# A change to a kernel

A Trainium2 kernel in Tile. Each change is traced through the code before it is run; then its result is given, and at the end why.

## The inputs

From the reference program:

~~~python
D_MODEL = 1024
BATCH = 1
SEQ = 1024
DEPTH = 2
F32 = jnp.float32
N_MIXERS = 4
GRID_W = 64
MEM_LEN = 256
NORM_EPS = 1e-6
ATT_HEADS = 16
ATT_KV_HEADS = 4
ATT_HEAD_DIM = D_MODEL // ATT_HEADS
ATT_Q_W = ATT_HEADS * ATT_HEAD_DIM
ATT_KV_W = ATT_KV_HEADS * ATT_HEAD_DIM
ROPE_THETA = 10000.0
WINDOW = 128
ATT_BLOCK = 128
NA_ROWS_MAX = 8
NA_COLS = 16
NA_QCOLS = 16
NA_KCOLS = NA_QCOLS + NA_COLS
X_HEADS = 4
X_HEAD_DIM = 128
X_W = X_HEADS * X_HEAD_DIM
HG_KEY_DIM = 128
HG_HEADS = D_MODEL // HG_KEY_DIM
HG_VAL_DIM = D_MODEL // HG_HEADS
HG_W = HG_HEADS * HG_KEY_DIM
HG_CHUNK = 16
SSM_INNER = 2 * D_MODEL
SSM_HEAD_DIM = 64
SSM_HEADS = SSM_INNER // SSM_HEAD_DIM
SSM_GROUPS = 8
SSM_HEADS_PER_GROUP = SSM_HEADS // SSM_GROUPS
SSM_STATE = 128
SSM_CONV = 5
SSM_CHUNK = 64
SSM_CONV_DIM = SSM_INNER + 2 * SSM_GROUPS * SSM_STATE
D_FF = 2816
FFN_CONV = 3
A_IN_W = ATT_Q_W + 2 * ATT_KV_W + X_W
B_IN_W = 5 * HG_W + X_W
D_IN_W = ATT_Q_W + 2 * ATT_KV_W + X_W
~~~

The reference program's inputs, by name, type and shape:

~~~text
x: float32 [1, 1024, 1024]
mem: float32 [1, 256, 1024]
norm_g: float32 [2, 4, 1024]
mem_norm_g: float32 [1024]
w_mem_kv: float32 [2, 1024, 1024]
a_w_in: float32 [1, 1024, 2048]
a_sink: float32 [1, 16]
a_w_out: float32 [1, 1536, 1024]
b_w_in: float32 [1, 1024, 5632]
b_lb_logits: float32 [2, 2, 1024]
b_norm_g: float32 [1, 1024]
b_w_out: float32 [1, 1536, 1024]
c_w_in: float32 [0, 1024, 6720]
c_conv_w: float32 [0, 5, 4096]
c_conv_b: float32 [0, 4096]
c_dt_bias: float32 [0, 2, 32]
c_a_log: float32 [0, 2, 32]
c_d: float32 [0, 32]
c_norm_g: float32 [0, 2048]
c_w_out: float32 [0, 2560, 1024]
d_w_in: float32 [0, 1024, 2048]
d_rpb: float32 [0, 16, 15, 31]
d_w_out: float32 [0, 1536, 1024]
ffn_w_in: float32 [2, 1024, 5632]
ffn_conv_w: float32 [2, 3, 2816]
ffn_conv_b: float32 [2, 2816]
ffn_w_out: float32 [2, 2816, 1024]
~~~

## The kernel

This version passes the check below. Parts that the changes do not touch are left out, as marked.

~~~python
import numpy as np
import concourse.bass as bass
import concourse.tile as tile
from concourse import mybir
F32 = mybir.dt.float32
F32R = mybir.dt.float32r
BF16 = mybir.dt.bfloat16
U8 = mybir.dt.uint8
AF = mybir.ActivationFunctionType
ALU = mybir.AluOpType
AX = mybir.AxisListType
PSUM = bass.MemoryType.PSUM
DRAM = bass.MemoryType.DRAM
P = 128
T = 1024
D = 1024
NT = T // P
KT = D // P
NF = 22
EPS = 1e-6
XSCALE = float(np.float32(128.0 ** -0.5))
NEG = -1e30
RING = 5
STAGE = 2
def build(tc, A, out, stop_after=None, dbg=None):
    nc = tc.nc
    act, dve, pool, pe = nc.scalar, nc.vector, nc.gpsimd, nc.tensor
    bc = lambda ap, shape: ap.to_broadcast(shape)
    dram = tc.alloc_tile_pool(name="dram", bufs=1, space=DRAM)
    oT = [dram.tile([12, P, T], F32, name=f"oT{l}") for l in range(2)]
    h1d = [dram.tile([T, D], F32, name=f"h1d{l}") for l in range(2)]
    h2d = dram.tile([T, D], F32, name="h2d")
    cp = tc.alloc_tile_pool(name="const", bufs=1)
    stg = tc.alloc_tile_pool(name="stage", bufs=STAGE)
    ring = tc.alloc_tile_pool(name="ring", bufs=RING)
    up = tc.alloc_tile_pool(name="uT", bufs=1)
    ident = cp.tile([P, P], F32, name="ident")
    nc.sync.dma_start(ident, A["ident"])
    nhalf = cp.tile([P, 8], F32, name="nhalf")
    pool.memset(nhalf, -0.5)
    uh = up.tile([P, KT, T], F32R, name="uh")
    ul = up.tile([P, KT, T], F32R, name="ul")
    def wunit(src, n=1024):
        st = stg.tile([P, 1024], F32, tag="st", name="st")
        h = ring.tile([P, 1024], F32R, tag="wh", name="wh")
        l = ring.tile([P, 1024], F32R, tag="wl", name="wl")
        nc.sync.dma_start(st[:, :n], src)
        act.copy(h[:, :n], st[:, :n])
        dve.tensor_tensor(l[:, :n], st[:, :n], h[:, :n].bitcast(F32), op=ALU.subtract)
        return h, l
    def mm3(o, ah, al, bh, bl, first, last):
        pe.matmul(o, ah, bh, start=first, stop=False)
        pe.matmul(o, ah, bl, start=False, stop=False)
        pe.matmul(o, al, bh, start=False, stop=last)
    def split(h, l, src):
        act.copy(h, src)
        dve.tensor_tensor(l, src, h.bitcast(F32), op=ALU.subtract)
    def rstd_of(pl, ss, n, count, tag):
        ms = pl.tile([P, n], F32, tag=tag + "ms", name=tag + "ms")
        dve.tensor_scalar(ms, ss, 1.0 / count, EPS, op0=ALU.mult, op1=ALU.add)
        rs = pl.tile([P, n], F32, tag=tag + "rs", name=tag + "rs")
        pool.tensor_tensor(rs, ms, nhalf[:, :n], op=ALU.pow)
        return rs
    def sumsq(pl, src, ss, tag="junk"):
        j = pl.tile([P, 1024], BF16, tag=tag, bufs=1, name=tag)
        n = src.shape[-1]
        act.activation(j[:, :n], src, AF.Square, accum_out=ss)
    def grow(pl, src_row, name):
        g = pl.tile([P, D], F32, tag=name, bufs=1, name=name)
        nc.sync.dma_start(g, src_row.to_broadcast([P, D]))
        return g
    def norm_T(pl, pst, src, g, dh, dl, t, tag="n"):
        ss = pl.tile([P, 1], F32, tag=tag + "ss", name=tag + "ss")
        sumsq(pl, src, ss)
        rs = rstd_of(pl, ss, 1, D, tag)
        u = pl.tile([P, D], F32, tag=tag + "u", name=tag + "u")
        dve.scalar_tensor_tensor(u, src, rs[:, 0:1], g, op0=ALU.mult, op1=ALU.mult)
        for b in range(2):
            ps = pst.tile([P, 4, P], F32, tag="pt", name="pt")
            for k in range(4):
                pe.transpose(ps[:, k, :], u[:, (4 * b + k) * P:(4 * b + k + 1) * P], ident)
            split(dh[:, 4 * b:4 * b + 4, t * P:(t + 1) * P],
                  dl[:, 4 * b:4 * b + 4, t * P:(t + 1) * P], ps)
    def memory_kv(l, kp, tp, pst, psb):
        mh = tp.tile([P, KT, 256], F32R, bufs=1, name="mh")
        ml = tp.tile([P, KT, 256], F32R, bufs=1, name="ml")
        g = grow(tp, A["mem_norm_g"], "gm")
        for t in range(2):
            mt = tp.tile([P, D], F32, tag="x", bufs=3, name="memt")
            nc.sync.dma_start(mt, A["mem"][t * P:(t + 1) * P, :])
            norm_T(tp, pst, mt, g, mh, ml, t)
        kmh = kp.tile([P, 4, 256], F32R, name="kmh")
        kml = kp.tile([P, 4, 256], F32R, name="kml")
        vmh = kp.tile([P, 2, 512], F32R, name="vmh")
        vml = kp.tile([P, 2, 512], F32R, name="vml")
        for h in range(4):
            wh, wl = wunit(A["wmk"][l, h])
            ps = psb.tile([P, 512], F32, tag="pb", name="pb")
            for k in range(KT):
                c = slice(k * P, (k + 1) * P)
                mm3(ps[:, :256], wh[:, c], wl[:, c], mh[:, k, :], ml[:, k, :], k == 0, k == KT - 1)
            split(kmh[:, h, :], kml[:, h, :], ps[:, :256])
        pv = [psb.tile([P, 512], F32, tag="pb", name="pb") for _ in range(2)]
        for u in range(4):
            wh, wl = wunit(A["wmv"][l, u])
            for i in range(2):
                k = 2 * u + i
                c = slice(i * 512, (i + 1) * 512)
                for t in range(2):
                    m = slice(t * P, (t + 1) * P)
                    mm3(pv[t], mh[:, k, m], ml[:, k, m], wh[:, c], wl[:, c], k == 0, k == KT - 1)
        for t in range(2):
            split(vmh[:, t, :], vml[:, t, :], pv[t])
        return kmh, kml, vmh, vml
    def cross(l, kv, wp, pst, psb):
        kmh, kml, vmh, vml = kv
        for h in range(4):
            wh, wl = wunit(A["wxq"][l, h])
            for b in range(2):
                ps = psb.tile([P, 512], F32, tag="pb", name="pb")
                for k in range(KT):
                    c = slice(k * P, (k + 1) * P)
                    m = slice(b * 512, (b + 1) * 512)
                    mm3(ps, wh[:, c], wl[:, c], uh[:, k, m], ul[:, k, m], k == 0, k == KT - 1)
                xh = wp.tile([P, 512], F32R, tag="xh", name="xh")
                xl = wp.tile([P, 512], F32R, tag="xl", name="xl")
                split(xh, xl, ps)
                pt = [wp.tile([P, 4, 256], F32, tag="xp", name="xp")]
                sums = wp.tile([P, 4], F32, tag="xsum", name="xsum")
                nm = wp.tile([P, 4], F32, tag="xnm", name="xnm")
                rd = wp.tile([P, 4], F32, tag="xrd", name="xrd")
                for i in range(2):
                    s = psb.tile([P, 2, 256], F32, tag="pb", name="pb")
                    for j in range(2):
                        m = slice((2 * i + j) * P, (2 * i + j + 1) * P)
                        mm3(s[:, j, :], xh[:, m], xl[:, m], kmh[:, h, :], kml[:, h, :], True, True)
                    e = slice(2 * i, 2 * i + 2)
                    dve.reduce_max(nm[:, e], s, axis=AX.X)
                    dve.tensor_scalar_mul(nm[:, e], nm[:, e], -XSCALE)
                    for j in range(2):
                        q = 2 * i + j
                        act.activation(pt[0][:, q, :], s[:, j, :], AF.Exp, bias=nm[:, q:q + 1],
                                       scale=XSCALE, accum_out=sums[:, q:q + 1])
                dve.reciprocal(rd, sums)
                for q in range(4):
                    pool.tensor_scalar_mul(pt[0][:, q, :], pt[0][:, q, :], rd[:, q:q + 1])
                po = psb.tile([P, 512], F32, tag="pb", name="pb")
                for m in range(2):
                    tp = pst.tile([P, 4, P], F32, tag="pt", name="pt")
                    for q in range(4):
                        pe.transpose(tp[:, q, :], pt[0][:, q, m * P:(m + 1) * P], ident)
                    ph = wp.tile([P, 512], F32R, tag="xph", name="xph")
                    pl = wp.tile([P, 512], F32R, tag="xpl", name="xpl")
                    split(ph, pl, tp.rearrange("p a b -> p (a b)"))
                    hd = slice(h * P, (h + 1) * P)
                    mm3(po, vmh[:, m, hd], vml[:, m, hd], ph, pl, m == 0, m == 1)
                ot = wp.tile([P, 512], F32, tag="xo", name="xo")
                act.copy(ot, po)
                nc.sync.dma_start(oT[l][8 + h, :, b * 512:(b + 1) * 512], ot)
    def window():
        ap_ = tc.alloc_tile_pool(name="attn", bufs=2, reuse_waits="tile")
        psp = tc.alloc_tile_pool(name="aps", bufs=1, space=PSUM, reuse_waits="tile")
        cos = ap_.tile([P, NT, 32], F32, bufs=1, name="cos")
        sin = ap_.tile([P, NT, 2, 32], F32, bufs=1, name="sin")
        wmask = ap_.tile([P, 384], F32, bufs=1, name="wmask")
        sk = ap_.tile([P, 16], F32, bufs=1, name="sk")
        sk8 = ap_.tile([P, 16], F32, bufs=1, name="sk8")
        nc.sync.dma_start(cos, A["cos"])
        nc.sync.dma_start(sin, A["sin"])
        nc.sync.dma_start(wmask, A["wmask"])
        nc.sync.dma_start(sk, A["a_sink"].to_broadcast([P, 16]))
        dve.tensor_scalar_mul(sk8, sk, 8.0)
        c4 = lambda ap: ap.rearrange("p (h a c) -> p h a c", a=2, c=32)
        def proj(g):
            us = [wunit(A["wqkv"][g, u], 768) for u in range(4)]
            qs = [ap_.tile([P, T], F32R, tag="qs", bufs=6, name="qs") for _ in range(4)]
            kh = ap_.tile([P, T], F32R, tag="kh", name="kh")
            kl = ap_.tile([P, T], F32R, tag="kl", name="kl")
            v = ap_.tile([P, NT, P], F32R, tag="v", name="v")
            for b in range(2):
                tps = None
                rqs = []
                for tt in range(4):
                    t = 4 * b + tt
                    ps = psp.tile([P, 384], F32, tag="pj", bufs=2, name="pj")
                    for k in range(KT):
                        wh, wl = us[k // 2]
                        c = slice((k % 2) * 384, (k % 2 + 1) * 384)
                        m = slice(t * P, (t + 1) * P)
                        mm3(ps, uh[:, k, m], ul[:, k, m], wh[:, c], wl[:, c], k == 0, k == KT - 1)
                    t1 = ap_.tile([P, 320], F32, tag="t1", name="t1")
                    t2 = ap_.tile([P, 320], F32, tag="t2", name="t2")
                    rq = ap_.tile([P, 384], F32, tag="rq", bufs=5, name="rq")
                    cb = bc(cos[:, t, :].unsqueeze(1).unsqueeze(1), [P, 5, 2, 32])
                    sb = bc(sin[:, t, :, :].unsqueeze(1), [P, 5, 2, 32])
                    dve.tensor_tensor(c4(t1), c4(ps[:, :320]), cb, op=ALU.mult)
                    dve.tensor_tensor(c4(t2), c4(ps[:, :320])[:, :, ::-1, :], sb, op=ALU.mult)
                    pool.tensor_tensor(rq[:, :320], t1, t2, op=ALU.add)
                    pool.tensor_tensor(rq[:, 320:], t1[:, 256:], t2[:, 256:], op=ALU.add)
                    act.copy(v[:, t, :64], ps[:, 320:])
                    dve.tensor_tensor(v[:, t, 64:], ps[:, 320:], v[:, t, :64].bitcast(F32), op=ALU.subtract)
                    rqs.append(rq)
                hs = slice(b * 512, (b + 1) * 512)
                for w in range(3):
                    tp = psp.tile([P, 4, P], F32, tag="pt", bufs=2, name="pt")
                    for tt in range(4):
                        pe.transpose(tp[:, tt, :], rqs[tt][:, w * P:(w + 1) * P], ident)
                    tp = tp.rearrange("p a b -> p (a b)")
                    if w == 2:
                        split(kh[:, hs], kl[:, hs], tp)
                    else:
                        lo, hi = slice(0, 64), slice(64, 128)
                        q0, q1 = qs[2 * w], qs[2 * w + 1]
                        act.copy(q0[lo, hs], tp[lo])
                        dve.tensor_tensor(q0[hi, hs], tp[lo], q0[lo, hs].bitcast(F32), op=ALU.subtract)
                        act.copy(q1[hi, hs], tp[hi])
                        dve.tensor_tensor(q1[lo, hs], tp[hi], q1[hi, hs].bitcast(F32), op=ALU.subtract)
            return qs, kh, kl, v
        def attend(g, qkv):
            qs, kh, kl, v = qkv
            for b in range(2):
                o = ap_.tile([64, 4, 512], F32, tag="o", bufs=1, name="o")
                for nn in range(4):
                    n = 4 * b + nn
                    lo, hi = max(n - 1, 0), min(n + 2, NT)
                    w = (hi - lo) * P
                    mo = (lo - (n - 1)) * P
                    sm = ap_.tile([P, 4, 384], F32, tag="sm", name="sm")
                    st = {x: ap_.tile([P, 4], F32, tag=x, name=x) for x in ("mx", "nm", "es", "su", "rd")}
                    for j in range(4):
                        s = psp.tile([P, 384], F32, tag="ps", bufs=2, name="ps")
                        m = slice(n * P, (n + 1) * P)
                        pe.matmul(s[:, :w], qs[j][:, m], kh[:, lo * P:hi * P], start=True, stop=False)
                        pe.matmul(s[:, :w], qs[j][:, m], kl[:, lo * P:hi * P], start=False, stop=True)
                        hd = 4 * g + j
                        dve.tensor_tensor_reduce(out=sm[:, j, :w], in0=s[:, :w], in1=wmask[:, mo:mo + w],
                                                 scale=1.0, scalar=sk8[:, hd:hd + 1], op0=ALU.add, op1=ALU.max,
                                                 accum_out=st["mx"][:, j:j + 1])
                    dve.tensor_scalar_mul(st["nm"], st["mx"], -0.125)
                    dve.tensor_tensor(st["es"], sk[:, 4 * g:4 * g + 4], st["nm"], op=ALU.add)
                    act.activation(st["es"], st["es"], AF.Exp)
                    for j in range(4):
                        act.activation(sm[:, j, :w], sm[:, j, :w], AF.Exp, bias=st["nm"][:, j:j + 1], scale=0.125,
                                       accum_out=st["su"][:, j:j + 1])
                    dve.tensor_tensor(st["su"], st["su"], st["es"], op=ALU.add)
                    dve.reciprocal(st["rd"], st["su"])
                    for j in range(4):
                        pool.tensor_scalar_mul(sm[:, j, :w], sm[:, j, :w], st["rd"][:, j:j + 1])
                    po = psp.tile([P, 4, P], F32, tag="po", bufs=2, name="po")
                    for c in range(hi - lo):
                        tp = psp.tile([P, 4, P], F32, tag="pt", bufs=2, name="pt")
                        for j in range(4):
                            pe.transpose(tp[:, j, :], sm[:, j, c * P:(c + 1) * P], ident)
                        ph = ap_.tile([P, 4, P], F32R, tag="ph", bufs=2, name="ph")
                        pl = ap_.tile([P, 4, P], F32R, tag="pl", bufs=2, name="pl")
                        split(ph, pl, tp)
                        pe.matmul(po, v[:, lo + c, :], ph, start=c == 0, stop=False)
                        pe.matmul(po, v[:, lo + c, :], pl, start=False, stop=c == hi - lo - 1)
                    ov = o[:, :, nn * P:(nn + 1) * P]
                    act.copy(ov, po[64:])
                    dve.tensor_tensor(ov, po[:64], ov, op=ALU.add)
                for hp in range(2):
                    nc.sync.dma_start(
                        oT[0][2 * g:2 * g + 2, hp * 64:(hp + 1) * 64, b * 512:(b + 1) * 512].rearrange("a d t -> d a t"),
                        o[:, hp::2, :])
        cur = proj(0)
        for g in range(4):
            attend(g, cur)
            if g < 3:
                cur = proj(g + 1)
        psp.release()
        ap_.release()
    def w_out(l, src, key):
        wp = tc.alloc_tile_pool(name=f"wo{l}", bufs=2, reuse_waits="tile")
        psp = tc.alloc_tile_pool(name=f"wops{l}", bufs=2, space=PSUM, reuse_waits="tile")
        g1 = grow(wp, A["norm_g"][l, 1:2, :], "g1")
        g2 = grow(wp, A["norm_g"][l, 2:3, :], "g2")
        y0 = wp.tile([P, NT, 512], F32, bufs=1, name="y0")
        for b in range(2):
            us = [wunit(A[key][b, u]) for u in range(6)] if RING >= 6 else None
            if us is None:
                us = []
                for u in range(6):
                    if u < RING:
                        us.append(wunit(A[key][b, u]))
                    else:
                        h = wp.tile([P, 1024], F32R, tag="xwh", bufs=1, name="xwh")
                        lo_ = wp.tile([P, 1024], F32R, tag="xwl", bufs=1, name="xwl")
                        st = stg.tile([P, 1024], F32, tag="st", name="st")
                        nc.sync.dma_start(st, A[key][b, u])
                        split(h, lo_, st)
                        us.append((h, lo_))
            for t in range(NT):
                ts_ = slice(t * P, (t + 1) * P)
                o = wp.tile([P, 12, P], F32, tag="o", bufs=1, name="o")
                nc.sync.dma_start(o, oT[l][:, :, ts_].rearrange("k p t -> p k t"))
                oh = wp.tile([P, 12, P], F32R, tag="oh", bufs=2, name="oh")
                ol = wp.tile([P, 12, P], F32R, tag="ol", bufs=2, name="ol")
                split(oh, ol, o)
                ps = psp.tile([P, 512], F32, tag="pb", bufs=4, name="pb")
                for k in range(12):
                    wh, wl = us[k // 2]
                    c = slice((k % 2) * 512, (k % 2 + 1) * 512)
                    mm3(ps, oh[:, k, :], ol[:, k, :], wh[:, c], wl[:, c], k == 0, k == 11)
                if b == 0:
                    act.copy(y0[:, t, :], ps)
                    continue
                x = wp.tile([P, D], F32, tag="x", bufs=1, name="x")
                nc.sync.dma_start(x, src[ts_, :])
                s2 = wp.tile([P, 2], F32, tag="s2", name="s2")
                sumsq(wp, y0[:, t, :], s2[:, 0:1])
                sumsq(wp, ps, s2[:, 1:2])
                ss = wp.tile([P, 1], F32, tag="ss1", name="ss1")
                dve.tensor_tensor(ss, s2[:, 0:1], s2[:, 1:2], op=ALU.add)
                rs = rstd_of(wp, ss, 1, D, "p")
                h1 = wp.tile([P, D], F32, tag="h1", bufs=2, name="h1")
# ... lines 317 to 323 left out
    def ffn(l, dst, gnext):
        fp = tc.alloc_tile_pool(name=f"ff{l}", bufs=2, reuse_waits="tile")
        psp = tc.alloc_tile_pool(name=f"ffps{l}", bufs=2, space=PSUM, reuse_waits="tile")
        cw = fp.tile([P, NF, 3], F32, bufs=1, name="cw")
        cb = fp.tile([P, NF], F32, bufs=1, name="cb")
        nc.sync.dma_start(cw, A["conv_w"][l])
        nc.sync.dma_start(cb, A["conv_b"][l])
        y = fp.tile([P, NT, D], F32, bufs=1, name="y")
        def first(f):
            wg, wu = wunit(A["ffw1"][l, 2 * f]), wunit(A["ffw1"][l, 2 * f + 1])
            pg = psp.tile([P, T], F32, tag="pgu", bufs=2, name="pg")
            pu = psp.tile([P, T], F32, tag="pgu", bufs=2, name="pu")
# ... lines 336 to 342 left out
            c = fp.tile([P, T], F32, tag="c", name="c")
# ... lines 344 to 348 left out
            hh = fp.tile([P, T], F32R, tag="hh", name="hh")
            hl = fp.tile([P, T], F32R, tag="hl", name="hl")
            split(hh, hl, c)
            return hh, hl
        def second(f, hid):
            hh, hl = hid
            wh, wl = wunit(A["ffw2"][l, f])
            for t in range(NT):
                m = slice(t * P, (t + 1) * P)
                for b in range(2):
                    c = slice(b * 512, (b + 1) * 512)
                    ps = psp.tile([P, 512], F32, tag="py", bufs=4, name="py")
# ... lines 361 to 371 left out
        np_ = tc.alloc_tile_pool(name=f"fn{l}", bufs=2, reuse_waits="tile")
        g3 = grow(np_, A["norm_g"][l, 3:4, :], "g3")
        g0 = grow(np_, A["norm_g"][l + 1, 0:1, :], "g0") if gnext else None
        for t in range(NT):
            ts_ = slice(t * P, (t + 1) * P)
            x = np_.tile([P, D], F32, tag="x", bufs=1, name="x")
            nc.sync.dma_start(x, h1d[l][ts_, :])
            ss = np_.tile([P, 1], F32, tag="ss1", name="ss1")
            sumsq(np_, y[:, t, :], ss)
# ... lines 381 to 383 left out
            dve.tensor_tensor(yt, yt, x, op=ALU.add)
            nc.sync.dma_start(dst[ts_, :], yt)
            if gnext:
                pst = PT(psp)
                norm_T(np_, pst, yt, g0, uh, ul, t)
        np_.release()
        psp.release()
        fp.release()
    class PT:
        def __init__(self, pl):
            self.pl = pl
        def tile(self, shape, dt, tag, name):
            return self.pl.tile(shape, dt, tag="py", bufs=4, name=name)
    def hgrn():
        l = 1
        wp = tc.alloc_tile_pool(name="hg", bufs=2, reuse_waits="tile")
        psp = tc.alloc_tile_pool(name="hgps", bufs=1, space=PSUM, reuse_waits="tile")
        one = lambda shape, name, dt=F32: wp.tile(shape, dt, bufs=1, name=name)
        lg = one([P, 2, 2, 8], "lg")
        nc.sync.dma_start(lg, A["lb_logits"])
        bng = one([P, 8], "bng")
        nc.sync.dma_start(bng, A["b_norm_g"])
        gm = [one([P, 512], f"gm{d}", U8) for d in range(2)]
        for d in range(2):
            gf = wp.tile([P, 512], F32, tag="E", bufs=4, name="gf")
            nc.sync.dma_start(gf, A["gmask"][d])
            dve.tensor_copy(gm[d], gf)
        smask = one([P, 512], "smask")
# ... lines 412 to 428 left out
        def proj(h):
            r = {"q": [], "s": [[], []]}
            us = [wunit(A["wvg"][h, u]) for u in range(2)]
            v = wp.tile([P, NT, P], F32, tag="v", name="v")
            gs = wp.tile([P, NT, P], F32, tag="gs", name="gs")
            for t2 in range(4):
                ps = psp.tile([P, 2, 2, P], F32, tag="pj", bufs=3, name="pj")
                for i in range(2):
                    m = slice((2 * t2 + i) * P, (2 * t2 + i + 1) * P)
                    for k in range(KT):
                        wh, wl = us[k // 4]
                        c = slice((k % 4) * 256, (k % 4 + 1) * 256)
                        mm3(ps[:, i, :, :].rearrange("p a b -> p (a b)"), uh[:, k, m], ul[:, k, m],
                            wh[:, c], wl[:, c], k == 0, k == KT - 1)
                e = slice(2 * t2, 2 * t2 + 2)
                act.activation(gs[:, e, :], ps[:, :, 1, :], AF.Sigmoid)
                dve.tensor_tensor(gs[:, e, :], ps[:, :, 1, :], gs[:, e, :], op=ALU.mult)
                dve.tensor_copy(v[:, e, :], ps[:, :, 0, :])
            r["v"], r["gs"] = v, gs
            us = [wunit(A["wqz"][h, u]) for u in range(3)]
            for b in range(2):
                for w in range(3):
                    ps = psp.tile([P, 512], F32, tag="pj", bufs=3, name="pj")
                    wh, wl = us[w]
                    m = slice(b * 512, (b + 1) * 512)
                    for k in range(KT):
                        c = slice(k * P, (k + 1) * P)
                        mm3(ps, wh[:, c], wl[:, c], uh[:, k, m], ul[:, k, m], k == 0, k == KT - 1)
                    if w == 0:
                        q = wp.tile([P, 512], F32, tag="q", bufs=3, name="q")
                        act.activation(q, ps, AF.Sigmoid)
                        dve.tensor_tensor(q, ps, q, op=ALU.mult)
                        r["q"].append(q)
                    else:
                        s = wp.tile([P, 512], F32, tag=f"s{w}", bufs=3, name="s")
                        act.activation(s, ps, AF.Sigmoid)
                        r["s"][w - 1].append(s)
            return r
        def direction(h, r, d, b, qin, S, first):
# ... lines 468 to 471 left out
            R = wp.tile([P, 512], F32, tag="R", bufs=2, name="R")
            B = wp.tile([P, 512], F32, tag="B", bufs=2, name="B")
            act.activation(R, k, AF.Ln)
            pool.tensor_scalar(k, k, -1.0, 1.0, op0=ALU.mult, op1=ALU.add)
            dve.tensor_tensor_scan(B[:, rev], smask, R[:, rev], 0.0, op0=ALU.mult, op1=ALU.add)
            def halves(x, n):
                x = x.rearrange("p (b a c) -> p b a c", a=2, c=n)
                return x[:, :, lt, :], x[:, :, er, :]
            def E():
                return wp.tile([P, 512], F32, tag="E", bufs=4, name="E")
# ... lines 482 to 484 left out
            pa = psp.tile([P, 4, P], F32, tag="pa", bufs=2, name="pa")
# ... lines 486 to 496 left out
            for c in range(4):
                cs = slice(c * P, (c + 1) * P)
                pe.matmul(pa[:, c, :], E2[:, cs], E1[:, cs], start=True, stop=True)
            def step(n):
                Bl, Be = halves(B, n)
                Rl, Re = halves(R, n)
                e = 0 if d else n - 1
                nb = 512 // (2 * n)
                dve.tensor_tensor(Re, Re, bc(Bl[:, :, e:e + 1], [P, nb, n]), op=ALU.add)
                dve.tensor_tensor(Bl, Bl, bc(Be[:, :, e:e + 1], [P, nb, n]), op=ALU.add)
            for n in (32, 64):
                step(n // 2)
                G = E()
# ... lines 510 to 526 left out
            EB, ER = E(), E()
            act.activation(EB, B, AF.Exp)
            act.activation(ER, R, AF.Exp)
            dec = wp.tile([P, 4], F32, tag="dec", bufs=2, name="dec")
# ... lines 531 to 537 left out
            tp = psp.tile([P, 4, P], F32, tag="pt", bufs=1, name="pt")
            for c in range(4):
                pe.transpose(tp[:, c, :], ER[:, c * P:(c + 1) * P], ident)
            kT = wp.tile([P, 4, P], F32, tag="kT", bufs=2, name="kT")
            act.copy(kT, tp)
            pu = psp.tile([P, 4, P], F32, tag="pu", bufs=1, name="pu")
# ... lines 544 to 555 left out
        def head(h, r):
            qin = [wp.tile([P, T], F32, tag=f"qin{d}", bufs=1, name="qin") for d in range(2)]
            S = [wp.tile([P, NT, P], F32, tag=f"S{d}", bufs=1, name="S") for d in range(2)]
            for d, b in ((0, 0), (1, 1), (0, 1), (1, 0)):
                direction(h, r, d, b, qin[d], S[d], False)
            for b in (1, 0):
                bs = slice(4 * b, 4 * b + 4)
                As = wp.tile([P, 4, P], F32, tag="As", bufs=2, name="As")
                pool.tensor_tensor(As, Am[0][:, bs, :], Am[1][:, bs, :], op=ALU.add)
                po = psp.tile([P, 4, P], F32, tag="po", bufs=1, name="po")
                ss = wp.tile([P, 4], F32, tag="oss", name="oss")
# ... lines 567 to 579 left out
                on = wp.tile([P, 4, P], F32, tag="on", bufs=1, name="on")
# ... lines 581 to 583 left out
                tp = psp.tile([P, 4, P], F32, tag="pt", bufs=1, name="pt")
                for c in range(4):
                    pe.transpose(tp[:, c, :], on[:, c, :], ident)
                ot = wp.tile([P, 4, P], F32, tag="ot", bufs=2, name="ot")
                act.activation(ot, tp, AF.Identity, scale=bng[:, h:h + 1])
                nc.sync.dma_start(oT[1][h, :, b * 512:(b + 1) * 512], ot.rearrange("p c t -> p (c t)"))
        cur = proj(0)
        for h in range(8):
            head(h, cur)
            if h < 7:
                cur = proj(h + 1)
        psp.release()
        wp.release()
    def mem_phase(l, norm_first):
        kp = tc.alloc_tile_pool(name=f"kv{l}", bufs=1, reuse_waits="tile")
        psp = tc.alloc_tile_pool(name=f"mps{l}", bufs=2, space=PSUM, reuse_waits="tile")
        psb = tc.alloc_tile_pool(name=f"mpb{l}", bufs=6, space=PSUM, reuse_waits="tile")
        tp = tc.alloc_tile_pool(name=f"mt{l}", bufs=2, reuse_waits="tile")
        if norm_first:
            g = grow(tp, A["norm_g"][0, 0:1, :], "g0")
            for t in range(NT):
                x = tp.tile([P, D], F32, tag="x", bufs=3, name="x")
                nc.sync.dma_start(x, A["x"][t * P:(t + 1) * P, :])
                norm_T(tp, psp, x, g, uh, ul, t)
        kv = memory_kv(l, kp, tp, psp, psb)
        tp.release()
        wp = tc.alloc_tile_pool(name=f"cx{l}", bufs=2, reuse_waits="tile")
        cross(l, kv, wp, psp, psb)
        wp.release()
        psb.release()
        psp.release()
        kp.release()
    phases = [
        ("mem0", lambda: mem_phase(0, True)),
        ("win", window),
        ("wo0", lambda: w_out(0, A["x"], "wout0")),
        ("ffn0", lambda: ffn(0, h2d, True)),
        ("mem1", lambda: mem_phase(1, False)),
        ("hgrn", hgrn),
        ("wo1", lambda: w_out(1, h2d, "wout1")),
        ("ffn1", lambda: ffn(1, out, False)),
    ]
    for name, f in phases:
# ... lines 627 to 633 left out
def prepare(i):
    c = np.ascontiguousarray
    f = {k: np.asarray(v) for k, v in i.items()}
    L = 2
    def units(w, cols):
        n = w.shape[1] // cols
        return c(w.reshape(8, P, n, cols).transpose(2, 1, 0, 3))
# ... lines 641 to 678 left out
    inv = (np.float32(10000.0) ** (-np.arange(32, dtype=np.float32) / np.float32(32))).astype(np.float32)
    ang = (np.arange(T, dtype=np.float32)[:, None] * inv[None, :]).astype(np.float32)
    co, si = np.cos(ang).astype(np.float32), np.sin(ang).astype(np.float32)
    a["cos"] = c(co.reshape(NT, P, 32).transpose(1, 0, 2))
    a["sin"] = c(np.stack([-si, si], 1).reshape(NT, P, 2, 32).transpose(1, 0, 2, 3))
    q, j = np.arange(P)[:, None], np.arange(384)[None, :]
    a["wmask"] = np.where((j >= q) & (j <= q + 256), 0.0, NEG).astype(np.float32)
    s, t = np.arange(P)[:, None], np.arange(P)[None, :]
    a["gmask"] = np.stack([np.tile((s <= t).astype(np.float32), (1, 4)), np.tile((s >= t).astype(np.float32), (1, 4))])
    return {k: c(v) for k, v in a.items()}
def kernel(**inputs):
    import concourse.bacc as _bacc
    from concourse.bass_utils import run_bass_kernel_spmd as _run
    arrays = prepare(inputs)
    nc = _bacc.Bacc("TRN2", target_bir_lowering=False, num_devices=1)
    aps = {k: nc.dram_tensor(f"in_{k}_dram", v.shape, mybir.dt.from_np(v.dtype), kind="ExternalInput").ap()
           for k, v in arrays.items()}
    out = nc.dram_tensor("out_0_dram", (T, D), F32, kind="ExternalOutput").ap()
    with tile.TileContext(nc) as tc:
        build(tc, aps, out)
    r = _run(nc, [{f"in_{k}_dram": v for k, v in arrays.items()}], core_ids=[0])
    return r.results[0]["out_0_dram"].reshape(1, T, D)
~~~

## The check

Each version is built for the chip and then run in the instruction-level simulator with its race detector on. The run must end, and the outputs must be finite and agree with the reference within bounds. A version can fail by a data race, a semaphore race, a deadlock, NaN or inf, wrong values, a read of memory that it has not written, or a refusal by the build. The simulator fills memory that was never written with NaN and refuses most reads of bytes that still belong to an earlier tile. Tile gives a tile its slot at its first write; tiles of one tag take their slots in the order in which the code first writes them, while other ready work may be reordered; a deadlock over slots is found when the kernel is built. The race detector takes semaphore waits and drains, with what follows from them, as order. Queue order serves between TensorE's matmuls and transposes, except in the row-tile case below; on another engine it does not order a compute instruction's write after an earlier compute instruction's read, whatever the distance. It also counts as data races, when nothing orders them, two engines on one PSUM bank and 32-partition quadrant, reads included; two matmuls from different row tiles of one tiling mode into one bank and quadrant; and two Pool instructions in which different Q7 cores both read or both write the same 16 partitions, the cores being counted from each operand's start partition. A wait on an engine's compute instruction covers its earlier compute instructions. Most reads of SBUF or PSUM bytes last written under another tensor's name are refused, padding included.

## Change 1, to the kernel above

~~~diff
--- before.py
+++ after.py
@@ -20,8 +20,9 @@
 EPS = 1e-6
 XSCALE = float(np.float32(128.0 ** -0.5))
 NEG = -1e30
-RING = 5
+RING = 4
 STAGE = 2
+QS = 10
 def build(tc, A, out, stop_after=None, dbg=None):
     nc = tc.nc
     act, dve, pool, pe = nc.scalar, nc.vector, nc.gpsimd, nc.tensor
@@ -81,6 +82,7 @@
                 pe.transpose(ps[:, k, :], u[:, (4 * b + k) * P:(4 * b + k + 1) * P], ident)
             split(dh[:, 4 * b:4 * b + 4, t * P:(t + 1) * P],
                   dl[:, 4 * b:4 * b + 4, t * P:(t + 1) * P], ps)
+    kvd = [dram.tile([4, P, 2, 256], F32, name=f"kvd{l}") for l in range(2)]
     def memory_kv(l, kp, tp, pst, psb):
         mh = tp.tile([P, KT, 256], F32R, bufs=1, name="mh")
         ml = tp.tile([P, KT, 256], F32R, bufs=1, name="ml")
@@ -89,17 +91,15 @@
             mt = tp.tile([P, D], F32, tag="x", bufs=3, name="memt")
             nc.sync.dma_start(mt, A["mem"][t * P:(t + 1) * P, :])
             norm_T(tp, pst, mt, g, mh, ml, t)
-        kmh = kp.tile([P, 4, 256], F32R, name="kmh")
-        kml = kp.tile([P, 4, 256], F32R, name="kml")
-        vmh = kp.tile([P, 2, 512], F32R, name="vmh")
-        vml = kp.tile([P, 2, 512], F32R, name="vml")
+        km = kp.tile([P, 4, 256], F32, name="km")
+        vm = kp.tile([P, 2, 512], F32, name="vm")
         for h in range(4):
             wh, wl = wunit(A["wmk"][l, h])
             ps = psb.tile([P, 512], F32, tag="pb", name="pb")
             for k in range(KT):
                 c = slice(k * P, (k + 1) * P)
                 mm3(ps[:, :256], wh[:, c], wl[:, c], mh[:, k, :], ml[:, k, :], k == 0, k == KT - 1)
-            split(kmh[:, h, :], kml[:, h, :], ps[:, :256])
+            act.copy(km[:, h, :], ps[:, :256])
         pv = [psb.tile([P, 512], F32, tag="pb", name="pb") for _ in range(2)]
         for u in range(4):
             wh, wl = wunit(A["wmv"][l, u])
@@ -110,53 +110,59 @@
                     m = slice(t * P, (t + 1) * P)
                     mm3(pv[t], mh[:, k, m], ml[:, k, m], wh[:, c], wl[:, c], k == 0, k == KT - 1)
         for t in range(2):
-            split(vmh[:, t, :], vml[:, t, :], pv[t])
-        return kmh, kml, vmh, vml
-    def cross(l, kv, wp, pst, psb):
-        kmh, kml, vmh, vml = kv
-        for h in range(4):
-            wh, wl = wunit(A["wxq"][l, h])
-            for b in range(2):
-                ps = psb.tile([P, 512], F32, tag="pb", name="pb")
-                for k in range(KT):
-                    c = slice(k * P, (k + 1) * P)
-                    m = slice(b * 512, (b + 1) * 512)
-                    mm3(ps, wh[:, c], wl[:, c], uh[:, k, m], ul[:, k, m], k == 0, k == KT - 1)
-                xh = wp.tile([P, 512], F32R, tag="xh", name="xh")
-                xl = wp.tile([P, 512], F32R, tag="xl", name="xl")
-                split(xh, xl, ps)
-                pt = [wp.tile([P, 4, 256], F32, tag="xp", name="xp")]
-                sums = wp.tile([P, 4], F32, tag="xsum", name="xsum")
-                nm = wp.tile([P, 4], F32, tag="xnm", name="xnm")
-                rd = wp.tile([P, 4], F32, tag="xrd", name="xrd")
-                for i in range(2):
-                    s = psb.tile([P, 2, 256], F32, tag="pb", name="pb")
-                    for j in range(2):
-                        m = slice((2 * i + j) * P, (2 * i + j + 1) * P)
-                        mm3(s[:, j, :], xh[:, m], xl[:, m], kmh[:, h, :], kml[:, h, :], True, True)
-                    e = slice(2 * i, 2 * i + 2)
-                    dve.reduce_max(nm[:, e], s, axis=AX.X)
-                    dve.tensor_scalar_mul(nm[:, e], nm[:, e], -XSCALE)
-                    for j in range(2):
-                        q = 2 * i + j
-                        act.activation(pt[0][:, q, :], s[:, j, :], AF.Exp, bias=nm[:, q:q + 1],
-                                       scale=XSCALE, accum_out=sums[:, q:q + 1])
-                dve.reciprocal(rd, sums)
-                for q in range(4):
-                    pool.tensor_scalar_mul(pt[0][:, q, :], pt[0][:, q, :], rd[:, q:q + 1])
-                po = psb.tile([P, 512], F32, tag="pb", name="pb")
-                for m in range(2):
-                    tp = pst.tile([P, 4, P], F32, tag="pt", name="pt")
-                    for q in range(4):
-                        pe.transpose(tp[:, q, :], pt[0][:, q, m * P:(m + 1) * P], ident)
-                    ph = wp.tile([P, 512], F32R, tag="xph", name="xph")
-                    pl = wp.tile([P, 512], F32R, tag="xpl", name="xpl")
-                    split(ph, pl, tp.rearrange("p a b -> p (a b)"))
-                    hd = slice(h * P, (h + 1) * P)
-                    mm3(po, vmh[:, m, hd], vml[:, m, hd], ph, pl, m == 0, m == 1)
-                ot = wp.tile([P, 512], F32, tag="xo", name="xo")
-                act.copy(ot, po)
-                nc.sync.dma_start(oT[l][8 + h, :, b * 512:(b + 1) * 512], ot)
+            act.copy(vm[:, t, :], pv[t])
+        nc.sync.dma_start(kvd[l][:, :, 0, :].rearrange("h p m -> p h m"), km)
+        for t in range(2):
+            nc.sync.dma_start(kvd[l][:, :, 1, t * P:(t + 1) * P].rearrange("h p d -> p h d"),
+                              vm[:, t, :].rearrange("p (h d) -> p h d", h=4))
+    def cross_head(l, h, wp):
+        kv = wp.tile([P, 2, 256], F32, tag="kv", bufs=1, name="kv")
+        kvh = wp.tile([P, 2, 256], F32R, tag="kvh", bufs=1, name="kvh")
+        kvl = wp.tile([P, 2, 256], F32R, tag="kvl", bufs=1, name="kvl")
+        nc.sync.dma_start(kv, kvd[l][h])
+        split(kvh, kvl, kv)
+        return *wunit(A["wxq"][l, h]), kvh, kvl
+    def cross_unit(l, h, b, head, wp, psp, tags):
+        wh, wl, kvh, kvl = head
+        ps = psp.tile([P, 512], F32, tag=tags["pj"][0], bufs=tags["pj"][1], name="pj")
+        for k in range(KT):
+            c = slice(k * P, (k + 1) * P)
+            m = slice(b * 512, (b + 1) * 512)
+            mm3(ps, wh[:, c], wl[:, c], uh[:, k, m], ul[:, k, m], k == 0, k == KT - 1)
+        xh = wp.tile([P, 512], F32R, tag="xh", bufs=1, name="xh")
+        xl = wp.tile([P, 512], F32R, tag="xl", bufs=1, name="xl")
+        split(xh, xl, ps)
+        p = wp.tile([P, 4, 256], F32, tag="sm", name="xp")
+        st = {x: wp.tile([P, 4], F32, tag=x, name=x) for x in ("nm", "su", "rd")}
+        for i in range(2):
+            s = psp.tile([P, 2, 256], F32, tag=tags["ps"][0], bufs=tags["ps"][1], name="ps")
+            for j in range(2):
+                m = slice((2 * i + j) * P, (2 * i + j + 1) * P)
+                mm3(s[:, j, :], xh[:, m], xl[:, m], kvh[:, 0, :], kvl[:, 0, :], True, True)
+            e = slice(2 * i, 2 * i + 2)
+            dve.reduce_max(st["nm"][:, e], s, axis=AX.X)
+            dve.tensor_scalar_mul(st["nm"][:, e], st["nm"][:, e], -XSCALE)
+            for j in range(2):
+                q = 2 * i + j
+                act.activation(p[:, q, :], s[:, j, :], AF.Exp, bias=st["nm"][:, q:q + 1],
+                               scale=XSCALE, accum_out=st["su"][:, q:q + 1])
+        dve.reciprocal(st["rd"], st["su"])
+        for q in range(4):
+            dve.tensor_scalar_mul(p[:, q, :], p[:, q, :], st["rd"][:, q:q + 1])
+        po = psp.tile([P, 512], F32, tag=tags["po"][0], bufs=tags["po"][1], name="po")
+        for m in range(2):
+            tp = psp.tile([P, 4, P], F32, tag=tags["pt"][0], bufs=tags["pt"][1], name="pt")
+            for q in range(4):
+                pe.transpose(tp[:, q, :], p[:, q, m * P:(m + 1) * P], ident)
+            ph = wp.tile([P, 4, P], F32R, tag="ph", name="ph")
+            pl = wp.tile([P, 4, P], F32R, tag="pl", name="pl")
+            split(ph, pl, tp)
+            f2 = lambda x: x.rearrange("p a b -> p (a b)")
+            hd = slice(m * P, (m + 1) * P)
+            mm3(po, kvh[:, 1, hd], kvl[:, 1, hd], f2(ph), f2(pl), m == 0, m == 1)
+        ot = wp.tile([P, 512], F32, tag="xo", bufs=1, name="xo")
+        act.copy(ot, po)
+        nc.sync.dma_start(oT[l][8 + h, :, b * 512:(b + 1) * 512], ot)
     def window():
         ap_ = tc.alloc_tile_pool(name="attn", bufs=2, reuse_waits="tile")
         psp = tc.alloc_tile_pool(name="aps", bufs=1, space=PSUM, reuse_waits="tile")
@@ -171,9 +177,13 @@
         nc.sync.dma_start(sk, A["a_sink"].to_broadcast([P, 16]))
         dve.tensor_scalar_mul(sk8, sk, 8.0)
         c4 = lambda ap: ap.rearrange("p (h a c) -> p h a c", a=2, c=32)
+        tags = {"pj": ("pj", 2), "ps": ("ps", 2), "pt": ("pt", 2), "po": ("po", 1)}
+        xhead = [None]
+        units = [(h, b) for h in range(4) for b in range(2)]
+        XU = [(0, 0), (0, 2), (0, 2), (2, 2)]
         def proj(g):
             us = [wunit(A["wqkv"][g, u], 768) for u in range(4)]
-            qs = [ap_.tile([P, T], F32R, tag="qs", bufs=6, name="qs") for _ in range(4)]
+            qs = [[None] * 2 for _ in range(4)]
             kh = ap_.tile([P, T], F32R, tag="kh", name="kh")
             kl = ap_.tile([P, T], F32R, tag="kl", name="kl")
             v = ap_.tile([P, NT, P], F32R, tag="v", name="v")
@@ -202,7 +212,7 @@
                     rqs.append(rq)
                 hs = slice(b * 512, (b + 1) * 512)
                 for w in range(3):
-                    tp = psp.tile([P, 4, P], F32, tag="pt", bufs=2, name="pt")
+                    tp = psp.tile([P, 4, P], F32, tag="ptq", bufs=1, name="ptq")
                     for tt in range(4):
                         pe.transpose(tp[:, tt, :], rqs[tt][:, w * P:(w + 1) * P], ident)
                     tp = tp.rearrange("p a b -> p (a b)")
@@ -210,17 +220,19 @@
                         split(kh[:, hs], kl[:, hs], tp)
                     else:
                         lo, hi = slice(0, 64), slice(64, 128)
-                        q0, q1 = qs[2 * w], qs[2 * w + 1]
-                        act.copy(q0[lo, hs], tp[lo])
-                        dve.tensor_tensor(q0[hi, hs], tp[lo], q0[lo, hs].bitcast(F32), op=ALU.subtract)
-                        act.copy(q1[hi, hs], tp[hi])
-                        dve.tensor_tensor(q1[lo, hs], tp[hi], q1[hi, hs].bitcast(F32), op=ALU.subtract)
+                        q0, q1 = [ap_.tile([P, 512], F32R, tag="qs", bufs=QS, name="qs") for _ in range(2)]
+                        qs[2 * w][b], qs[2 * w + 1][b] = q0, q1
+                        act.copy(q0[lo], tp[lo])
+                        dve.tensor_tensor(q0[hi], tp[lo], q0[lo].bitcast(F32), op=ALU.subtract)
+                        act.copy(q1[hi], tp[hi])
+                        dve.tensor_tensor(q1[lo], tp[hi], q1[hi].bitcast(F32), op=ALU.subtract)
             return qs, kh, kl, v
         def attend(g, qkv):
             qs, kh, kl, v = qkv
             for b in range(2):
-                o = ap_.tile([64, 4, 512], F32, tag="o", bufs=1, name="o")
                 for nn in range(4):
+                    if nn % 2 == 0:
+                        o = ap_.tile([64, 4, 256], F32, tag="o", bufs=2, name="o")
                     n = 4 * b + nn
                     lo, hi = max(n - 1, 0), min(n + 2, NT)
                     w = (hi - lo) * P
@@ -229,9 +241,9 @@
                     st = {x: ap_.tile([P, 4], F32, tag=x, name=x) for x in ("mx", "nm", "es", "su", "rd")}
                     for j in range(4):
                         s = psp.tile([P, 384], F32, tag="ps", bufs=2, name="ps")
-                        m = slice(n * P, (n + 1) * P)
-                        pe.matmul(s[:, :w], qs[j][:, m], kh[:, lo * P:hi * P], start=True, stop=False)
-                        pe.matmul(s[:, :w], qs[j][:, m], kl[:, lo * P:hi * P], start=False, stop=True)
+                        m = slice(nn * P, (nn + 1) * P)
+                        pe.matmul(s[:, :w], qs[j][b][:, m], kh[:, lo * P:hi * P], start=True, stop=False)
+                        pe.matmul(s[:, :w], qs[j][b][:, m], kl[:, lo * P:hi * P], start=False, stop=True)
                         hd = 4 * g + j
                         dve.tensor_tensor_reduce(out=sm[:, j, :w], in0=s[:, :w], in1=wmask[:, mo:mo + w],
                                                  scale=1.0, scalar=sk8[:, hd:hd + 1], op0=ALU.add, op1=ALU.max,
@@ -245,8 +257,8 @@
                     dve.tensor_tensor(st["su"], st["su"], st["es"], op=ALU.add)
                     dve.reciprocal(st["rd"], st["su"])
                     for j in range(4):
-                        pool.tensor_scalar_mul(sm[:, j, :w], sm[:, j, :w], st["rd"][:, j:j + 1])
-                    po = psp.tile([P, 4, P], F32, tag="po", bufs=2, name="po")
+                        dve.tensor_scalar_mul(sm[:, j, :w], sm[:, j, :w], st["rd"][:, j:j + 1])
+                    po = psp.tile([P, 4, P], F32, tag="po", bufs=1, name="po")
                     for c in range(hi - lo):
                         tp = psp.tile([P, 4, P], F32, tag="pt", bufs=2, name="pt")
                         for j in range(4):
@@ -256,13 +268,20 @@
                         split(ph, pl, tp)
                         pe.matmul(po, v[:, lo + c, :], ph, start=c == 0, stop=False)
                         pe.matmul(po, v[:, lo + c, :], pl, start=False, stop=c == hi - lo - 1)
-                    ov = o[:, :, nn * P:(nn + 1) * P]
+                    ov = o[:, :, (nn % 2) * P:(nn % 2 + 1) * P]
                     act.copy(ov, po[64:])
                     dve.tensor_tensor(ov, po[:64], ov, op=ALU.add)
-                for hp in range(2):
-                    nc.sync.dma_start(
-                        oT[0][2 * g:2 * g + 2, hp * 64:(hp + 1) * 64, b * 512:(b + 1) * 512].rearrange("a d t -> d a t"),
-                        o[:, hp::2, :])
+                    if nn % 2 == 1:
+                        ts_ = slice((n - 1) * P, (n + 1) * P)
+                        for hp in range(2):
+                            nc.sync.dma_start(
+                                oT[0][2 * g:2 * g + 2, hp * 64:(hp + 1) * 64, ts_].rearrange("a d t -> d a t"),
+                                o[:, hp::2, :])
+                for _ in range(XU[g][b]):
+                    xh_, xb_ = units.pop(0)
+                    if xb_ == 0:
+                        xhead[0] = cross_head(0, xh_, ap_)
+                    cross_unit(0, xh_, xb_, xhead[0], ap_, psp, tags)
         cur = proj(0)
         for g in range(4):
             attend(g, cur)
@@ -284,8 +303,8 @@
                     if u < RING:
                         us.append(wunit(A[key][b, u]))
                     else:
-                        h = wp.tile([P, 1024], F32R, tag="xwh", bufs=1, name="xwh")
-                        lo_ = wp.tile([P, 1024], F32R, tag="xwl", bufs=1, name="xwl")
+                        h = wp.tile([P, 1024], F32R, tag="xwh", bufs=6 - RING, name="xwh")
+                        lo_ = wp.tile([P, 1024], F32R, tag="xwl", bufs=6 - RING, name="xwl")
                         st = stg.tile([P, 1024], F32, tag="st", name="st")
                         nc.sync.dma_start(st, A[key][b, u])
                         split(h, lo_, st)
@@ -389,6 +408,11 @@
         np_.release()
         psp.release()
         fp.release()
+    class Both:
+        def __init__(self, a, b):
+            self.a, self.b = a, b
+        def tile(self, shape, dt, tag, bufs, name):
+            return (self.a if tag == "pt" else self.b).tile(shape, dt, tag=tag, bufs=bufs, name=name)
     class PT:
         def __init__(self, pl):
             self.pl = pl
@@ -597,7 +621,7 @@
     def mem_phase(l, norm_first):
         kp = tc.alloc_tile_pool(name=f"kv{l}", bufs=1, reuse_waits="tile")
         psp = tc.alloc_tile_pool(name=f"mps{l}", bufs=2, space=PSUM, reuse_waits="tile")
-        psb = tc.alloc_tile_pool(name=f"mpb{l}", bufs=6, space=PSUM, reuse_waits="tile")
+        psb = tc.alloc_tile_pool(name=f"mpb{l}", bufs=2, space=PSUM, reuse_waits="tile")
         tp = tc.alloc_tile_pool(name=f"mt{l}", bufs=2, reuse_waits="tile")
         if norm_first:
             g = grow(tp, A["norm_g"][0, 0:1, :], "g0")
@@ -605,11 +629,16 @@
                 x = tp.tile([P, D], F32, tag="x", bufs=3, name="x")
                 nc.sync.dma_start(x, A["x"][t * P:(t + 1) * P, :])
                 norm_T(tp, psp, x, g, uh, ul, t)
-        kv = memory_kv(l, kp, tp, psp, psb)
+        memory_kv(l, kp, tp, psp, psb)
         tp.release()
-        wp = tc.alloc_tile_pool(name=f"cx{l}", bufs=2, reuse_waits="tile")
-        cross(l, kv, wp, psp, psb)
-        wp.release()
+        if l:
+            wp = tc.alloc_tile_pool(name=f"cx{l}", bufs=2, reuse_waits="tile")
+            tags = {"pj": ("pb", 2), "ps": ("psc", 2), "pt": ("pt", 2), "po": ("po", 2)}
+            for h in range(4):
+                hd = cross_head(l, h, wp)
+                for b in range(2):
+                    cross_unit(l, h, b, hd, wp, Both(psp, psb), tags)
+            wp.release()
         psb.release()
         psp.release()
         kp.release()
@@ -694,7 +723,7 @@
     aps = {k: nc.dram_tensor(f"in_{k}_dram", v.shape, mybir.dt.from_np(v.dtype), kind="ExternalInput").ap()
            for k, v in arrays.items()}
     out = nc.dram_tensor("out_0_dram", (T, D), F32, kind="ExternalOutput").ap()
-    with tile.TileContext(nc) as tc:
+    with tile.TileContext(nc, schedule_with_timeline_sim=True) as tc:
         build(tc, aps, out)
     r = _run(nc, [{f"in_{k}_dram": v for k, v in arrays.items()}], core_ids=[0])
     return r.results[0]["out_0_dram"].reshape(1, T, D)
~~~

### Trace

1. The diff, hunk by hunk.
   - Constants: `RING` goes 5→4 (tags `wh`, `wl`), and `QS = 10` is new.
   - `kvd`: two DRAM tiles [4,128,2,256].
   - `memory_kv`: `km`, `vm` in F32 replace four F32R tiles, and three DMAs store them to `kvd[l]`.
   - `cross` becomes `cross_head` (tags `kv`, `kvh`, `kvl`) and `cross_unit` (tags `xh`, `xl`, `sm`, `nm`, `su`, `rd`, `ph`, `pl`, `xo`, plus PSUM tags from a dict).
   - `window`: `tags`, `units`, `XU`; `qs` becomes half tiles [128,512]; a new PSUM tag `ptq`; `o` is halved with two slots; `po` has one slot; the scaling moves from Pool to VectorE; cross units are interleaved.
   - `w_out`: `xwh`, `xwl` get `6 - RING` = 2 slots.
   - `Both` routes PSUM tags; `mem_phase` gives `psb` 2 slots and runs cross only for l=1.
   - `TileContext` gets a scheduling option.

2. Does `kvd` carry the right bytes? `km[p,h,m]` goes to `kvd[l][h,p,0,m]`. For t=0 and 1, `vm[p,t,128h+d]` goes to `kvd[l][h,p,1,128t+d]`. These fill columns 0..255 of both rows for every h, so `nc.sync.dma_start(kv, kvd[l][h])` reads only written bytes. The consumer `kvh[:, 1, hd]` with `hd = slice(m * P, ...)` is the old `vmh[:, m, h*128:...]`, and `kvh[:, 0, :]` is the old `kmh[:, h, :]`. Every DMA pattern has three dims with partitions first on the SBUF side. The rounding split now follows an exact F32 copy, so its values are unchanged.

3. Is the DRAM round trip ordered? The Trainium skill warns that a DMA reading what an earlier DMA wrote needs the first one's completion semaphore. `kvd` comes from the `dram` tile pool, as `oT` does, so its accesses are in the tracked tile history and the read gets a wait on all three writes. Closed by `kvd = [dram.tile(...)]`.

4. PSUM banks in `window`: pj 2 + ps 2 + pt 2 + ptq 1 + po 1 = 8, exactly all. A cross `pj` tile of 512 fp32 is 2048 B, one bank. In mem1: `pt` 2 in `psp`, then `pb` 2, `psc` 2 and `po` 2 in `psb`, again 8. `Both.tile` receives `tag`, `bufs` and `name` as keywords from each call in `cross_unit`, and sends only "pt" to `psp`. In `memory_kv`, `pv` holds two `pb` tiles at once, and the preceding `ps` is finished after `act.copy(km[:, h, :], ...)`. Two slots suffice.

5. SBUF in `window`, in bytes per partition. Outer: const 512+32, stage 8192, ring 4·8192=32768, uT 65536, giving 107040. `attn`: cos, sin, wmask, sk, sk8 4736; qs 10·2048=20480; kh, kl, v 24576; t1, t2 5120; rq 7680; sm 12288; five small tags padded to 32 B 320; ph, pl 8192; o 2·4096=8192; kv, kvh, kvl 6144; xh, xl, xo 6144. That is 103872, and 210912 in all. The usable space is about 208 KiB, about 212,800, leaving about 1,900. The former total also comes to 210912: 115232 outside and 95680 inside. It fits. In `w_out` the ring loses 8192 and `xwh`/`xwl` gain 8192; mem phases shrink.

6. Can slots deadlock? Ring first: `proj(g)` holds 4 units at once, exactly RING. The head unit from `cross_head` is allocated after `attend` of that block; its last reader, `cross_unit(…, b=1)`, precedes `proj(g+1)` in code. So the next four wait on work that needs none of them. `w_out` holds units 0..3 in the ring and 4, 5 in two `xwh` slots; for b=1 the six wait on the b=0 matmuls, all earlier in code. `hgrn` uses 2 then 3. `first` holds 2 and `second` 1; their caller is left out, but each takes its units inside its own call.

7. The remaining tags: `qs` needs 8 per group out of 10, and group g+1's third to eighth tiles wait on `attend(g)` reads, earlier in code. `rq` needs 4 of 5. `ptq` has one slot, used one w at a time. `po` has one slot: `attend` reads it into `ov` before the next n. `xh`, `xl`, `xo`, `kv` with one slot each wait only on earlier units. Since a tag's tiles are first written in code order, the earliest unfinished instruction always finds its slot held only by finished work. No cycle appears.

8. Indices of the half `qs` tiles. For b, w∈{0,1}: `qs[2 * w][b], qs[2 * w + 1][b] = q0, q1`, so all eight entries are set before `return`. In `attend`, `m = slice(nn * P, ...)` on `qs[j][b]` addresses global tile 4b+nn. First trip n=0: columns 0..127 of half 0; n=5: b=1, nn=1, columns 128..255; n=7: 384..511. Each is the old column range less 512b. Both partition halves are written (copy and residual), so no NaN is read.

9. Output staging. `o` is made at nn=0 and 2. At nn=1, `ts_` = (n-1)·128..(n+1)·128, so 0..255 for b=0; at n=7 it is 768..1023. `ov` takes columns 0..127 for even nn and 128..255 for odd nn, so the tile is full before both DMAs. Source and destination are both [64,2,256]. Cross writes `oT[0][8+h]`, attention 0..7: disjoint.

10. Cross schedule: `XU` totals 2+2+4=8 units, all popped; each pair starts at b=0, so `xhead[0]` is refreshed for every h. `uh` and `ul` are not rewritten in `window`. `oT[0]` rows are read only in `w_out`, behind tracked waits.

11. Does sharing `sm` expose stale bytes? `xp` covers 4096 of 6144 B. Every one of its columns is written by the four Exp activations before scaling and transposing. An attention tile at n=0 has w=256, and the reduce, Exp, scale and transposes stay in `:w` (c=0,1). `nm`, `su`, `rd` get all four columns written before whole-tile reads. `pj` and `ps` readers also stay inside what matmuls wrote. None escapes.

12. Engines. `dve.tensor_scalar_mul` on `sm` and `p` uses SBUF operands at partition 0, legal in place. `reduce_max` takes one PSUM input. Score groups `s[:, j, :]` for j=0 and 1 share a bank, each opened with start; the Trainium skill says start clears bits, not data, and j=0 has finished accumulating by then. ScalarE and VectorE readings of one bank in `split` are serialised by the bank tracker. `f2(ph)` gives a [128,512] moving operand, within one bank. `return *wunit(...), kvh, kvl` is valid Python and unpacks to four names.

13. Parts of `direction`, `first`, `second`, `head`, `prepare` and `w_out` are left out, and the timeline scheduling option's inner working is not shown; nothing printed makes it drop a dependency. No fault was found. The riskiest new access is the load of `kvd[0][h]` in `window`, closed by the DRAM tile's tracking and by the complete fill in step 2. The next risk is space with about 1,900 B spare, closed by the sum. The forecast is a pass.

Verdict before the run: it passes the check (chance of passing: 80 in 100).

### Result

The version passed the check.

## Why change 1 passed

A near version deadlocked:

~~~text
DeadlockException: Deadlock detected!
Tile kv_4336 (needed by I-4339, InstDMACopy from kernel.py::122) is waiting for a slot of tag 'kv' (without tag= or offset=, a tile's tag is its name) of pool 'attn' (bufs=1); all of that tag's slots are held by kv_3233.
Tile kvh_3234 (needed by I-3237, InstTensorCopy from kernel.py::57) is waiting for a slot of tag 'kvh' (without tag= or offset=, a tile's tag is its name) of pool 'attn' (bufs=1); all of that tag's slots are held by kvh_1495.
[cut]
~~~

From that version to this one:

~~~diff
--- before.py
+++ after.py
@@ -181,5 +181,5 @@
         xhead = [None]
         units = [(h, b) for h in range(4) for b in range(2)]
-        XU = [(0, 1), (0, 1), (1, 1), (2, 2)]
+        XU = [(0, 0), (0, 2), (0, 2), (2, 2)]
         def proj(g):
             us = [wunit(A["wqkv"][g, u], 768) for u in range(4)]
~~~

The place that could most easily have locked is the weight ring. `proj(g)` takes four units at once (`us = [wunit(...) for u in range(4)]`) and `RING = 4`. `cross_head` takes a further `wh`/`wl` pair, held until the `b` = 1 unit of that head has read it.

The line that keeps this right is `XU = [(0, 0), (0, 2), (0, 2), (2, 2)]`. Both units of a head come in one visit, so its pair is released by work that precedes the next `proj` in code.

The near version's `(0, 1), (0, 1)` placed unit (0,0) at the end of `attend(0)` and (0,1) at the end of `attend(1)`. Head 0 then kept one ring slot across `proj(1)`, leaving three for four units. The fourth waits for `cross_unit` (0,1), whose `pj` tile comes after those of `proj(1)`, which need the fourth unit.

The printed waits fit: likely `kvh_1495` is head 0, never released, `kvh_3234` is head 1 and `kv_4336` head 2, queued behind it. The ring entry itself is not in the printed part. The deciding rule is the stated one of the check: a tile gets its slot at its first write, in code order within a tag. A build deadlock gives no program, so nothing reaches a chip.

The trace in hindsight. The forecast was right. Step 6 decided it: the head's last reader "precedes `proj(g+1)` in code", so four new units fit four slots. Step 10 supplies the other half, that each head's two units are popped together. One inference was too strong: step 7 concludes from the code order of a tag's tiles alone that every slot is held only by finished work, yet the near version keeps that order and locks; to conclude that, one also needs the last reader of each holder to come earlier in code, as step 6 checks for the ring. No other false step was found. Step 5's sum recounts to 107040 + 103872 = 210912, leaving about 1,900 of about 212,800, and step 4's eight banks recount both in `window` and in mem1. The pass settles the space total, the slot order and the `kvd` round trip in the simulator. Step 6 on `first` and `second` and step 13 rest partly on left-out lines and an option whose working is not printed.

To carry over. When work holding a slot of a shared ring is interleaved with a stage that takes every slot of that ring, check that the holder's last reader comes before that stage in code.
